# A change to a kernel

A Trainium2 kernel in raw Bass. Each change is traced through the code before it is run; then its result is given, and at the end why.

## The inputs

From the reference program:

~~~python
D_MODEL = 2048
BATCH = 1
SEQ = 256
DEPTH = 1
SSM_EXPAND = 2
SSM_D_INNER = SSM_EXPAND * D_MODEL
SSM_HEAD_DIM = 64
SSM_HEADS = SSM_D_INNER // SSM_HEAD_DIM
SSM_GROUPS = 8
SSM_HEADS_PER_GROUP = SSM_HEADS // SSM_GROUPS
SSM_STATE = 128
SSM_CONV = 4
SSM_CHUNK = 256
SSM_CONV_CH = SSM_D_INNER + 2 * SSM_GROUPS * SSM_STATE
ATT_HEAD_DIM = 64
ATT_HEADS = D_MODEL // (2 * ATT_HEAD_DIM)
ATT_QK = 2 * ATT_HEADS * ATT_HEAD_DIM
ATT_V = ATT_HEADS * 2 * ATT_HEAD_DIM
Q_BLOCK = 128
ROPE_THETA = 10000.0
FFN_HIDDEN = (((8 * D_MODEL + 2) // 3 + 255) // 256) * 256
IN_SIZES = (SSM_D_INNER, SSM_CONV_CH, SSM_HEADS, ATT_QK, ATT_QK, ATT_V, D_MODEL, D_MODEL)
IN_TOTAL = sum(IN_SIZES)
NORM_EPS = 1e-6
SUBLN_EPS = 1e-5
kernel_name = "hybrid_gated_ssd_diffattn_swiglu"
_drawn_inputs = setup_inputs
def setup_inputs(seed: int = 0) -> dict:
    key = jax.random.key(seed)
    ks = jax.random.split(key, 24)
    f32 = jnp.float32
    L = DEPTH
    def normal(k, shape, scale):
        return jax.random.normal(k, shape, f32) * scale
    dt0 = jnp.exp(jax.random.uniform(ks[5], (L, SSM_HEADS), f32, math.log(1e-3), math.log(1e-1)))
    return {
        'x': normal(ks[0], (BATCH, SEQ, D_MODEL), 1.0),
        'mix_norm_w': 1.0 + normal(ks[1], (L, D_MODEL), 0.02),
        'w_in': normal(ks[2], (L, D_MODEL, IN_TOTAL), D_MODEL ** -0.5),
        'conv_w': normal(ks[3], (L, SSM_CONV, SSM_CONV_CH), SSM_CONV ** -0.5),
        'conv_b': normal(ks[4], (L, SSM_CONV_CH), 0.02),
        'dt_bias': dt0 + jnp.log(-jnp.expm1(-dt0)),
        'a_log': jnp.log(jax.random.uniform(ks[6], (L, SSM_HEADS), f32, 1.0, 16.0)),
        'd_skip': 1.0 + normal(ks[7], (L, SSM_HEADS), 0.02),
        'ssm_norm_w': 1.0 + normal(ks[8], (L, SSM_D_INNER), 0.02),
        'w_ssm_proj': normal(ks[9], (L, SSM_D_INNER, D_MODEL), SSM_D_INNER ** -0.5),
        'q_norm_w': 1.0 + normal(ks[10], (L, ATT_HEAD_DIM), 0.02),
        'k_norm_w': 1.0 + normal(ks[11], (L, ATT_HEAD_DIM), 0.02),
        'lambda_q1': normal(ks[12], (L, ATT_HEAD_DIM), 0.1),
        'lambda_k1': normal(ks[13], (L, ATT_HEAD_DIM), 0.1),
        'lambda_q2': normal(ks[14], (L, ATT_HEAD_DIM), 0.1),
        'lambda_k2': normal(ks[15], (L, ATT_HEAD_DIM), 0.1),
        'subln_w': 1.0 + normal(ks[16], (L, 2 * ATT_HEAD_DIM), 0.02),
        'w_attn_proj': normal(ks[17], (L, ATT_V, D_MODEL), ATT_V ** -0.5),
        'w_out': normal(ks[18], (L, D_MODEL, D_MODEL), D_MODEL ** -0.5),
        'ffn_norm_w': 1.0 + normal(ks[19], (L, D_MODEL), 0.02),
        'w_ffn_gate': normal(ks[20], (L, D_MODEL, FFN_HIDDEN), D_MODEL ** -0.5),
        'w_ffn_up': normal(ks[21], (L, D_MODEL, FFN_HIDDEN), D_MODEL ** -0.5),
        'w_ffn_down': normal(ks[22], (L, FFN_HIDDEN, D_MODEL), FFN_HIDDEN ** -0.5),
    }
def setup_inputs(seed=0):
    import zlib
    import numpy as np
    out = dict(_drawn_inputs(seed))
    spreads = {}
    factors = {'conv_b': 4.219,
     'd_skip': 8.0,
     'ssm_norm_w': 5.824,
     'q_norm_w': 6.723,
     'k_norm_w': 7.165,
     'lambda_q2': 8.0,
     'subln_w': 7.018,
     'ffn_norm_w': 4.587}
    for name, (base, spread) in spreads.items():
        noise = np.random.default_rng([zlib.crc32(name.encode()), seed]).standard_normal(out[name].shape)
        drawn = base * np.exp(spread * noise) if base else spread * noise
        out[name] = __import__('jax').numpy.asarray(drawn.astype(out[name].dtype))
    for name, factor in factors.items():
        out[name] = (out[name] * factor).astype(out[name].dtype)
    return out
~~~

## The kernel

This version passes the check below. Parts that the changes do not touch are left out, as marked.

~~~python
from contextlib import ExitStack, contextmanager
import concourse.bass as bass
import numpy as np
from concourse import mybir
F32 = mybir.dt.float32
F32R = mybir.dt.float32r
BF16 = mybir.dt.bfloat16
ALU = mybir.AluOpType
ACT = mybir.ActivationFunctionType
AX = mybir.AxisListType.X
P = 128
T = 256
TT = T // P
D = 2048
KD = D // P
DI = 2 * D
KI = DI // P
HS = 64
HP = 64
G = 8
HG = HS // G
NS = 128
TAPS = 4
XBC = DI + 2 * G * NS
NA = 16
DH = 64
STARTED = 2
FF = 5632
KF = FF // P
CW = 512
CT = CW // P
UK = 2
RING = 4
LEAD = 4
UPC = KD // UK
WARM_START, WARM_TILE, WARM_UNIT = 8, 4, 3
H_STEPS = ((4, 5), (6,), (7,), (), (), (), (), ())
H_UNITS = ((2, 3), (4, 5), (6,), (7,), (), (), (), ())
X_PIECES = ((0, 1), (1, 2), (2, 4), (4, 6), (6, 8))
SETS = KD // (2 * UK)
SEVEN = 2
RAWS = 4 * SETS
PRODUCTS = ("P1", "P2", "P3", "P5", "P7", "P6", "P4")
FIRST7 = 4 * SEVEN
AFTER7 = FIRST7 + len(PRODUCTS)
OPERANDS = RAWS + len(PRODUCTS) - 4
RAW_SLOT = (0, 3, 2, 0, 1, 2, 3)
S1, S2, S3, S4 = 0, 1, 2, 3
COL_Z = 0
COL_X = DI
COL_BC = COL_X + DI
COL_DT = COL_X + XBC
COL_Q = COL_DT + HS
COL_K = COL_Q + D
COL_V = COL_K + D
COL_GS = COL_V + D
COL_GA = COL_GS + D
NORM_EPS = 1e-6
SUBLN_EPS = 1e-5
LAM_INIT = 0.8 - 0.6 * float(np.exp(-0.3 * 0))
MASKED = -1e30
MAX, SUM, INVERSE, RATIO, SQUARES, SCRATCH, RSTD, ATT_COLUMNS = 0, 4, 8, 12, 14, 16, 18, 32
C_ID, C_TRI, C_MASK_SL, C_MASK_QK, C_ROPE = 0, P, 2 * P, 3 * P, 4 * P
C_ALL = C_ROPE + TT * 2 * DH
R_CONV = 2 * (XBC // P)
R_MIX, R_BIAS = 0, KD
R_FFN, R_SSM = R_BIAS + XBC // P, R_BIAS + XBC // P + KD
R_SUB = R_SSM + KI
R_ALL = R_SUB + 1
# ... lines 70 to 72 left out
    row, col = np.arange(P)[:, None], np.arange(P)[None, :]
# ... lines 74 to 82 left out
        at = C_ROPE + t * 2 * DH
# ... lines 84 to 86 left out
    def __init__(self):
        self.base, self.n, self.slot = 0, 0, 0
    def step(self, k=1):
        self.n += k
        self.slot += k
        return self.base + self.n
    def now(self, k=0):
        return self.base + self.n + k
@contextmanager
def repeat(engine, times, counts):
    before = [t.n for t, _ in counts]
    with engine.Fori(0, times) as i:
        for (t, per), n in zip(counts, before):
            t.base, t.n = i * per + n, 0
        yield i
        for t, per in counts:
            assert t.n == per, (t.n, per)
    for (t, per), n in zip(counts, before):
        t.base, t.n = 0, n + times * per
def layer(nc, x, mix_norm_w, w_in, conv_w, conv_b, dt_bias, a_log, d_skip, ssm_norm_w, w_ssm_proj,
# ... lines 107 to 109 left out
    with ctx:
        base = -(-nc.sbuf_base // 64) * 64
        def at(name, kb, shape, dtype=F32):
            return nc.alloc_sbuf_tensor_at(name, shape, dtype, offset=base + int(kb * 1024))
        def sem(name):
            return ctx.enter_context(nc.semaphore(name))
        w_raw = at("w_raw", 0, [P, RING, UK, CW])
        w_hi = at("w_hi", 16, [P, RING, UK, CW], F32R)
        w_lo = at("w_lo", 32, [P, RING, UK, CW], F32R)
        h_hi = at("h_hi", 48, [P, KD, T], F32R)
        h_lo = at("h_lo", 64, [P, KD, T], F32R)
        x2T_hi = at("x2T_hi", 48, [P, KD, T], F32R)
        x2T_lo = at("x2T_lo", 64, [P, KD, T], F32R)
# ... lines 123 to 136 left out
        (x_ss, x_scratch, x_rstd, y_ss, y_scratch, y_scale, x2_sums, x2_scratch, x2_scale, lam_dots, lam_parts) = (
            small[:, TT * n:TT * (n + 1)] for n in range(11))
# ... lines 139 to 174 left out
        after = at("after", 201, [P, P])
# ... lines 176 to 190 left out
        x2 = at("x2", 183, [P, TT, D])
        a_hi = at("a_hi", 87, [P, KF, T], F32R)
        a_lo = at("a_lo", 131, [P, KF, T], F32R)
        gate_f = at("gate_f", 175, [P, TT, CW])
        up_f = at("up_f", 179, [P, TT, CW])
        x2_sq = at("x2_sq", 87, [P, TT, D])
        s_hi = at("s_hi", 199, [P, 4, UK, P], F32R)
        s_lo = at("s_lo", 203, [P, 4, UK, P], F32R)
        h_sum = at("h_sum", 175, [P, 2 * UK, T])
        s_sum = at("s_sum", 179, [P, 4, UK, P])
        out_row = at("out_row", 175, [P, 2, TT, CW])
        acs_dram = nc.dram_tensor("acs_scratch", (HS, T), F32, kind="Internal").ap()
        acc = [ctx.enter_context(nc.psum_tensor(f"acc{p}", [P, 2, CW], F32)) for p in range(2)]
        side = ctx.enter_context(nc.psum_tensor("side", [P, 4, CW], F32))
        raw_in = [sem(f"raw_in{r}") for r in range(RING)]
        hi_ready = sem("hi_ready")
        lo_ready = sem("lo_ready")
        mm_done = sem("mm_done")
        acc_free = [sem(f"acc_free{p}") for p in range(2)]
# ... lines 210 to 213 left out
        dve_step, pool_step = sem("dve_step"), sem("pool_step")
# ... lines 215 to 240 left out
        y_hi_ready, y_lo_ready, y_added = sem("y_hi_ready"), sem("y_lo_ready"), sem("y_added")
        m_ready, m_T, m_hi_ready, m_lo_ready = sem("m_ready"), sem("m_T"), sem("m_hi_ready"), sem("m_lo_ready")
        x2_in, x2_ready, x2_T, x2_hi_ready, x2_lo_ready = (sem(n) for n in (
            "x2_in", "x2_ready", "x2_T", "x2_hi_ready", "x2_lo_ready"))
        x2_ss, x2_rstd = sem("x2_ss"), sem("x2_rstd")
        s_summed, s_hi_ready, s_lo_ready = sem("s_summed"), sem("s_hi_ready"), sem("s_lo_ready")
        weights_summed, p1_ready, mids_free, gates_summed = (sem(n) for n in ("weights_summed", "p1_ready", "mids_free", "gates_summed"))
        gate_f_ready, a_ready, a_T, a_hi_ready, a_lo_ready = (sem(n) for n in (
            "gate_f_ready", "a_ready", "a_T", "a_hi_ready", "a_lo_ready"))
        early_rows, out_done_act = sem("early_rows"), sem("out_done_act")
        out_ready, out_done = sem("out_ready"), [sem(f"out_done{p}") for p in range(2)]
        block = ctx.enter_context(nc.Block())
        conv_rows = conv_w[0].rearrange("j (m p) -> (j m) p", p=P)
        @block.sync
        def _(sp):
            unit = Tally()
            def load(source, row_tile, col):
                r = unit.slot % RING
                if not (unit.n < RING and isinstance(unit.base, int)):
                    sp.wait_ge(lo_ready, unit.now(1 - RING))
                src = source[0, row_tile * P:(row_tile + UK) * P, bass.ds(col, CW)]
                sp.dma_start(w_raw[:, r], src.rearrange("(k p) n -> p k n", p=P)).then_inc(raw_in[r], 16)
                unit.step()
            def chunk(source, col, units=UPC):
                for u in range(units):
                    load(source, u * UK, col)
# ... lines 267 to 326 left out
            with repeat(sp, FF // CW, [(unit, OPERANDS)]) as i:
                for s in range(SETS):
# ... lines 329 to 333 left out
                    else:
                        for source, row in ((w_ffn_gate, first), (w_ffn_gate, second), (w_ffn_up, first), (w_ffn_up, second)):
                            load(source, row, i * CW)
            def store(c):
                for t in range(TT):
                    sp.wait_ge(out_ready, TT * c + t + 1)
                    sp.dma_start(out[0, t * P:(t + 1) * P, c * CW:(c + 1) * CW], out_row[:, c % 2, t]).then_inc(out_done[c % 2], 16)
            for c in range(D // CW):
                for u in range(KF // UK):
                    load(w_ffn_down, u * UK, c * CW)
                    if c and u == KF // UK // 2:
                        store(c - 1)
            c = D // CW - 1
            sp.wait_ge(out_ready, TT * c + 1)
            sp.dma_start(out[0, 0:P, c * CW:(c + 1) * CW], out_row[:, c % 2, 0]).then_inc(out_done[c % 2], 16)
            sp.wait_ge(out_ready, TT * c + 3)
            sp.dma_start(out[0, P:T, c * CW + CW // 2:(c + 1) * CW], out_row[:, c % 2, 1, CW // 2:CW]).then_inc(out_done[c % 2], 16)
            for p in range(2):
                sp.wait_ge(out_done[p], 16 * TT * D // CW // 2)
        @block.scalar
        def _(act):
# ... lines 355 to 363 left out
            def split_hi(extra=0, held=RING):
                s, r = unit.n - extra, unit.slot % RING
                act.wait_ge(raw_in[r], unit.base * (16 // RING) + 16 * (s // RING + 1))
                if not (isinstance(unit.base, int) and s < RING):
                    act.wait_ge(mm_done, unit.now(1 - held))
                nc.scalar.activation(w_hi[:, r], w_raw[:, r], ACT.Copy).then_inc(hi_ready, 1)
                unit.step()
            def chunk_done():
                act.wait_ge(mm_done, unit.now(-LEAD))
            def sums(p):
                return acc[p][:].rearrange("p b (n t) -> p (b n) t", t=T)
# ... lines 375 to 429 left out
            def side_columns():
                return side[:, 2:4].rearrange("p b (n t) -> p (b n) t", t=T)
            def conv_first_taps(source, tile, buf, n):
                return nc.scalar.activation(buf, source, ACT.Identity, bias=cols[:, bass.ds(tile + (R_BIAS + n), 1)],
                                            scale=taps[:, TAPS - 1, bass.ds(tile + n, 1)])
# ... lines 435 to 608 left out
            def product_hi(i):
                act.wait_ge(a_T, i + 1)
                nc.scalar.activation(a_hi[:, bass.ds(i * CT, CT)], side[:, 0:2].rearrange("p b (n t) -> p (b n) t", t=T),
                                     ACT.Copy).then_inc(a_hi_ready, 1)
            def operand_hi(i, at):
                if at == OPERANDS:
                    unit.slot = 0
                if FIRST7 <= at < AFTER7:
                    n = at - FIRST7
                    source = RAW_SLOT[n]
                    if n < 3:
                        act.wait_ge(raw_in[source], raw.now(RAWS // 2) * (16 // RING) + 16)
                    else:
                        act.wait_ge(weights_summed, i * 4 + (n - 2))
                else:
                    nth = at if at < FIRST7 else at - (OPERANDS - RAWS)
                    source = nth % RING
                    act.wait_ge(raw_in[source], raw.now(nth - source) * (16 // RING) + 16)
                held = RING if at < OPERANDS else (3, 3, 3, 7)[at - OPERANDS]
                act.wait_ge(mm_done, unit.now(1 - held))
                nc.scalar.activation(w_hi[:, unit.slot % RING], w_raw[:, source], ACT.Copy).then_inc(hi_ready, 1)
                unit.step()
            def ffn_pair(i, head):
                for at in range(OPERANDS):
                    operand_hi(i, at + LEAD)
                    if head and at == 1:
                        act.wait_ge(s_summed, 1)
                        nc.scalar.activation(s_hi[:], s_sum[:], ACT.Copy).then_inc(s_hi_ready, 1)
                    if head and at == 2:
                        residual_hi(3)
                    if head and at in (3, 4):
                        t = at - 3
                        nc.scalar.activation(x2_sq[:, t], x2[:, t], ACT.Square, accum_out=x2_sums[:, t:t + 1]).then_inc(x2_ss, 1)
                    if not head and at == 3:
                        product_hi(i - 1)
                    if at == FIRST7 + 1:
                        act.wait_ge(mm_done, unit.now(-LEAD - 1))
                        if not head:
                            act.wait_ge(a_ready, i)
                        nc.scalar.activation(gate_f[:, 0], side[:, 2], ACT.Copy).then_inc(p1_ready, 1)
                    if at == AFTER7 + 1:
                        if head:
                            act.wait_ge(x2_rstd, 1)
                        act.wait_ge(gates_summed, i + 1)
                        nc.scalar.activation(gate_f[:, 0], gate_f[:, 0], ACT.Silu, scale=x2_scale[:, 0:1])
                        nc.scalar.activation(up_f[:, 1], up_f[:, 1], ACT.Silu, scale=x2_scale[:, 1:2]).then_inc(gate_f_ready, 1)
                raw.step(RAWS)
            raw = Tally()
            raw.n = unit.n - LEAD
            ffn_pair(0, True)
            with repeat(act, FF // CW - 1, [(unit, OPERANDS), (raw, RAWS)]) as i:
                ffn_pair(i + 1, False)
            for n in range(4 * (KF // UK) - LEAD):
                split_hi(unit.n - LEAD - n - raw.n)
                if n == 2:
                    product_hi(FF // CW - 1)
            c = D // CW - 1
            act.wait_ge(out_ready, TT * c + 2)
            nc.scalar.dma_start(out[0, P:T, c * CW:c * CW + CW // 2], out_row[:, c % 2, 1, 0:CW // 2]).then_inc(out_done_act, 16)
            act.wait_ge(out_done_act, 16)
        @block.vector
        def _(dve):
            unit, own = Tally(), Tally()
            def link(instruction):
                instruction.then_inc(dve_step, 1)
                dve.wait_ge(dve_step, own.step())
            def split_lo():
                r = unit.slot % RING
                dve.wait_ge(hi_ready, unit.now(1))
                nc.vector.tensor_tensor(w_lo[:, r], w_raw[:, r], w_hi[:, r].bitcast(F32), ALU.subtract).then_inc(lo_ready, 1)
                unit.step()
            def chunk_done():
                dve.wait_ge(mm_done, unit.now(-LEAD))
            def sums(p):
                return acc[p][:].rearrange("p b (n t) -> p (b n) t", t=T)
            nc.vector.memset(ones[:], 1.0).then_inc(ones_ready, 1)
# ... lines 685 to 727 left out
            def per_head(tile):
                return tile.rearrange("p t (h d) -> p t h d", d=DH)
# ... lines 730 to 771 left out
            def side_columns():
                return side[:, 2:4].rearrange("p b (n t) -> p (b n) t", t=T)
# ... lines 774 to 1035 left out
            def product_lo(i):
                dve.wait_ge(a_hi_ready, i + 1)
                cut = bass.ds(i * CT, CT)
                nc.vector.tensor_tensor(a_lo[:, cut], side[:, 0:2].rearrange("p b (n t) -> p (b n) t", t=T),
                                        a_hi[:, cut].bitcast(F32), ALU.subtract).then_inc(a_lo_ready, 1)
# ... lines 1041 to 1060 left out
            def weights_sum(at, one, other):
                return nc.vector.tensor_tensor(w_raw[:, at], w_raw[:, one], w_raw[:, other], ALU.add).then_inc(weights_summed, 1)
            def ffn_pair(i, head):
                for at in range(OPERANDS):
                    operand_lo(at + LEAD)
                    if head and at == 0:
                        stationary_sums()
                    if head and at == 2:
                        dve.wait_ge(s_hi_ready, 1)
                        nc.vector.tensor_tensor(s_lo[:], s_sum[:], s_hi[:].bitcast(F32), ALU.subtract).then_inc(s_lo_ready, 1)
                    if head and at == 3:
                        residual_lo(D // CW - 1)
                    if not head and at == 3:
                        product_lo(i - 1)
                    if at == FIRST7 - LEAD:
                        dve.wait_ge(raw_in[1], raw.now(RAWS // 2) * (16 // RING) + 16)
                        weights_sum(0, 0, 1)
                    if at == FIRST7 - LEAD + 2:
                        weights_sum(1, 1, 2)
                        dve.wait_ge(weights_summed, i * 4 + 2)
                        weights_sum(2, 0, 2)
                    if at == FIRST7 - LEAD + 3:
                        dve.wait_ge(weights_summed, i * 4 + 3)
                        weights_sum(3, 2, 3)
                    if at == AFTER7 - 2:
                        dve.wait_ge(mm_done, unit.now(-LEAD))
                        dve.wait_ge(p1_ready, i + 1)
                        if not head:
                            dve.wait_ge(a_T, i)
                        link(nc.vector.tensor_tensor(up_f[:, 0], side[:, 1], gate_f[:, 0], ALU.subtract))
                        link(nc.vector.tensor_tensor(up_f[:, 1], up_f[:, 0], side[:, 3], ALU.subtract))
                    if at == AFTER7 - 1:
                        nc.vector.tensor_tensor(up_f[:, 0], side[:, 0], up_f[:, 0], ALU.add)
                        nc.vector.tensor_tensor(gate_f[:, 1], side[:, 0], up_f[:, 1], ALU.add).then_inc(mids_free, 1)
                    if at == AFTER7:
                        dve.wait_ge(mm_done, unit.now(1 - LEAD))
                        nc.vector.tensor_tensor(gate_f[:, 0], acc[0][:, 0], gate_f[:, 0], ALU.add)
                        nc.vector.tensor_tensor(up_f[:, 1], acc[0][:, 1], up_f[:, 1], ALU.subtract).then_inc(gates_summed, 1)
                        dve.wait_ge(gates_summed, i + 1)
                        nc.vector.sem_inc(acc_free[0], 1)
                    if at == OPERANDS - 2:
                        dve.wait_ge(mm_done, unit.now(1 - LEAD))
                        dve.wait_ge(mids_free, i + 1)
                        nc.vector.tensor_tensor(up_f[:, 0], acc[1][:, 0], up_f[:, 0], ALU.add)
                        link(nc.vector.tensor_tensor(gate_f[:, 1], acc[1][:, 1], gate_f[:, 1], ALU.add))
                        nc.vector.sem_inc(acc_free[1], 1)
                if head:
                    dve.wait_ge(x2_rstd, 1)
                dve.wait_ge(gate_f_ready, i + 1)
                nc.vector.scalar_tensor_tensor(out=up_f[:, 0], in0=up_f[:, 0], scalar=x2_scale[:, 0:1], in1=gate_f[:, 0],
                                               op0=ALU.mult, op1=ALU.mult)
                nc.vector.scalar_tensor_tensor(out=up_f[:, 1], in0=gate_f[:, 1], scalar=x2_scale[:, 1:2], in1=up_f[:, 1],
                                               op0=ALU.mult, op1=ALU.mult).then_inc(a_ready, 1)
                raw.step(RAWS)
            raw = Tally()
            raw.n = unit.n - LEAD
            ffn_pair(0, True)
            with repeat(dve, FF // CW - 1, [(unit, OPERANDS), (raw, RAWS), (own, 3)]) as i:
                ffn_pair(i + 1, False)
            for c in range(D // CW):
                final = c == D // CW - 1
                for u in range(KF // UK - (LEAD if final else 0)):
                    split_lo()
                    if c == 0 and u == 3:
                        product_lo(FF // CW - 1)
                if final:
                    dve.wait_ge(out_done[c % 2], 16 * TT)
                    dve.wait_ge(early_rows, 1)
                    for first, last in ((0, 0), (0, CW // 2), (CW // 2, CW)):
                        t = 1 if last else 0
                        if last == CW // 2:
                            dve.wait_ge(mm_done, unit.now(0))
                        part = slice(first, last if t else CW)
                        nc.vector.tensor_tensor(out_row[:, c % 2, t, part], acc[c % 2][:, t, part],
                                                x2[:, t, c * CW + first:c * CW + (last if t else CW)], ALU.add).then_inc(out_ready, 1)
                    continue
                dve.wait_ge(mm_done, unit.now(-LEAD))
                if c >= 2:
                    dve.wait_ge(out_done[c % 2], 16 * TT)
                cut = slice(c * CW, (c + 1) * CW)
                for t in range(TT):
                    nc.vector.tensor_tensor(out_row[:, c % 2, t], acc[c % 2][:, t], x2[:, t, cut], ALU.add).then_inc(out_ready, 1)
                dve.wait_ge(out_ready, TT * (c + 1))
                nc.vector.sem_inc(acc_free[c % 2], 1)
        @block.gpsimd
        def _(pool):
            own = Tally()
            def rsqrt(out, mean_of, sums_at, tmp, eps):
                n = sums_at.shape[1]
                nc.gpsimd.tensor_tensor(tmp, sums_at, constant[1 / mean_of][:, 0:n], ALU.mult).then_inc(pool_step, 1)
                pool.wait_ge(pool_step, own.step())
                nc.gpsimd.tensor_tensor(tmp, tmp, constant[eps][:, 0:n], ALU.add).then_inc(pool_step, 1)
                pool.wait_ge(pool_step, own.step())
                return nc.gpsimd.tensor_tensor(out, tmp, power[:, 0:n], ALU.pow)
            pool.wait_ge(ones_ready, 1)
            nc.gpsimd.affine_select(ident, ones[:], [[-1, P]], ALU.is_equal, 0.0, base=0, channel_multiplier=1).then_inc(ident_ready, 1)
            constant = {}
            for n, value in enumerate((1 / D, 1 / DH, 1 / (2 * DH), 1 / CW, NORM_EPS, SUBLN_EPS)):
                constant[value] = pool_constants[:, n]
                nc.gpsimd.memset(constant[value], value)
            nc.gpsimd.memset(power, -0.5).then_inc(pool_step, 1)
            pool.wait_ge(pool_step, own.step())
            for t in range(TT):
# ... lines 1164 to 1179 left out
            def tail(g):
                pool.wait_ge(y_squared, g + 1)
                rsqrt(y_scale, CW, y_ss, y_scratch, SUBLN_EPS).then_inc(y_rstd, 1)
# ... lines 1183 to 1186 left out
            def group(g):
# ... lines 1188 to 1198 left out
                last.then_inc(skip_ready, 1)
            pool.wait_ge(const_in, 16)
            pool.wait_ge(acs_ready, 2)
            pool.dma_start(acs_dram[:], acsT[:]).then_inc(acs_out, 16)
            pool.wait_ge(acs_out, 16)
            loads(0)
            group(0)
            with repeat(pool, G - 1, [(own, 2)]) as i:
                pool.wait_ge(decay_exp, i * 2 + 2)
                loads(i + 1)
                tail(i)
                group(i + 1)
            tail(G - 1)
            pool.wait_ge(x2_ss, TT)
            rsqrt(x2_scale, D, x2_sums, x2_scratch, NORM_EPS).then_inc(x2_rstd, 1)
        @block.tensor
        def _(pe):
            unit, pair = Tally(), Tally()
            def rows_unit(p, k0, stat_hi, stat_lo, first, last):
                r = unit.slot % RING
                pe.wait_ge(lo_ready, unit.step())
                for kk in range(UK):
                    for t in range(TT):
                        cut = slice(t * P, (t + 1) * P)
                        for n, (a, w) in enumerate(((stat_hi, w_hi), (stat_hi, w_lo), (stat_lo, w_hi))):
                            done = nc.tensor.matmul(acc[p][:, t], a[:, k0 + kk, cut], w[:, r, kk], start=first and kk == n == 0,
                                                    stop=last and kk == UK - 1 and n == 2)
                done.then_inc(mm_done, 1)
            def chunk(p, hi, lo, units=UPC, between=None):
                pe.wait_ge(acc_free[p], pair.now(1))
                for u in range(units):
                    rows_unit(p, u * UK, hi, lo, u == 0, u == units - 1)
                    if between is not None:
                        between(u)
                if p:
                    pair.step()
            def transpose(out_at, in_):
                return nc.tensor.transpose(out_at, in_, ident)
            def keep_warm(times):
                for _ in range(times):
                    nc.tensor.matmul(acc[1][:, 0, 0:P], ones[:], ones[:], start=True, stop=True)
# ... lines 1240 to 1273 left out
            def vectors_between(u):
                if u == 4:
                    vector_columns()
# ... lines 1277 to 1410 left out
            def tail_between(g):
                def between(u):
                    if u in (2, 3):
                        y_products(g, u - 2)
                return between
# ... lines 1416 to 1453 left out
            def last_columns(u):
                if u == 0:
                    y_columns(G - 1)
# ... lines 1457 to 1465 left out
            def ssm_between(c):
                def between(u):
                    if c and u == 3:
                        merged_columns(c - 1)
                return between
# ... lines 1471 to 1490 left out
            for c in range(D // CW):
                chunk(c % 2, m_hi, m_lo, between=out_between(c))
            def products_columns(i):
                pe.wait_ge(a_ready, i + 1)
                pe.wait_ge(mids_free, i + 1)
                for n in range(CT):
                    for t in range(TT):
                        at_col = (n % 2) * T + t * P
                        last = transpose(side[:, n // 2, at_col:at_col + P], up_f[:, t, n * P:(n + 1) * P])
                last.then_inc(a_T, 1)
            def one_product(out_at, hi_of, lo_of, first, last):
                r = unit.slot % RING
                pe.wait_ge(lo_ready, unit.step())
                for kk in range(UK):
                    for n, (a, w) in enumerate(((hi_of(kk), w_hi), (hi_of(kk), w_lo), (lo_of(kk), w_hi))):
                        done = nc.tensor.matmul(out_at, a, w[:, r, kk], start=first and kk == n == 0, stop=last and kk == UK - 1 and n == 2)
                done.then_inc(mm_done, 1)
            def seven_products():
                k = 2 * UK * SEVEN
                def block(n, t):
                    cut = slice(t * P, (t + 1) * P)
                    return [lambda kk, x=x: x[:, k + n * UK + kk, cut] for x in (x2T_hi, x2T_lo)]
                def sums(n):
                    return [lambda kk, s=s: s[:, n, kk] for s in (s_hi, s_lo)]
                one_product(side[:, 2], *block(0, 0), True, True)
                one_product(acc[0][:, 0], *block(1, 0), False, False)
                one_product(acc[1][:, 0], *sums(S4), False, False)
                one_product(side[:, 0], *sums(S1), True, True)
                one_product(side[:, 3], *sums(S3), True, True)
                one_product(side[:, 1], *sums(S2), True, True)
                one_product(acc[0][:, 1], *block(1, 1), False, False)
            def ffn_pair(i, head):
                unit.slot = 0
                for s in range(SETS):
                    if s == SEVEN:
                        if head:
                            pe.wait_ge(s_lo_ready, 1)
                            pe.wait_ge(x2_lo_ready, 4)
                        else:
                            pe.wait_ge(a_lo_ready, i)
                        seven_products()
                        continue
                    for p in range(2):
                        if s == 0:
                            pe.wait_ge(acc_free[p], pair.now(1))
                        for n in range(2):
                            rows_unit(p, 2 * UK * s + UK * n, x2T_hi, x2T_lo, s == n == 0, s == SETS - 1 and n == 1)
                            if head and s == 0 and p == 0 and n == 1:
                                residual_columns(3)
                            if not head and s == 0 and p == 1 and n == 0:
                                products_columns(i - 1)
                pair.step()
            pe.wait_ge(x2_lo_ready, 3)
            ffn_pair(0, True)
            with repeat(pe, FF // CW - 1, [(unit, OPERANDS), (pair, 1)]) as i:
                ffn_pair(i + 1, False)
            unit.slot = 0
            def last_ffn(u):
                if u == 2:
                    products_columns(FF // CW - 1)
                if u == KF // UK - 3:
                    pe.wait_ge(a_lo_ready, FF // CW)
            def final_unit(p, k0, stat_hi, stat_lo):
                r = unit.slot % RING
                pe.wait_ge(lo_ready, unit.step())
                for t in range(TT):
                    cut = slice(t * P, (t + 1) * P)
                    for kk in range(UK):
                        for n, (a, w) in enumerate(((stat_hi, w_hi), (stat_hi, w_lo), (stat_lo, w_hi))):
                            done = nc.tensor.matmul(acc[p][:, t], a[:, k0 + kk, cut], w[:, r, kk], start=False, stop=kk == UK - 1 and n == 2)
                    if t == 0:
                        done.then_inc(early_rows, 1)
                done.then_inc(mm_done, 1)
            pe.wait_ge(a_lo_ready, FF // CW - 1)
            chunk(0, a_hi, a_lo, KF // UK, between=last_ffn)
            chunk(1, a_hi, a_lo, KF // UK)
            chunk(0, a_hi, a_lo, KF // UK)
            pe.wait_ge(acc_free[1], pair.now(1))
            for u in range(KF // UK - 1):
                rows_unit(1, u * UK, a_hi, a_lo, u == 0, False)
            final_unit(1, KF - UK, a_hi, a_lo)
            pair.step()
def kernel(**inputs):
    import concourse.bacc as bacc
    from concourse.bass_utils import run_bass_kernel_spmd
    nc = bacc.Bacc("TRN2", target_bir_lowering=False, num_devices=1)
    names = ("x", "mix_norm_w", "w_in", "conv_w", "conv_b", "dt_bias", "a_log", "d_skip", "ssm_norm_w", "w_ssm_proj",
             "q_norm_w", "k_norm_w", "lambda_q1", "lambda_k1", "lambda_q2", "lambda_k2", "subln_w", "w_attn_proj",
             "w_out", "ffn_norm_w", "w_ffn_gate", "w_ffn_up", "w_ffn_down")
    arrays = {f"in_{n}": np.ascontiguousarray(inputs[n]) for n in names}
    arrays["in_consts"] = constants()
    aps = [nc.dram_tensor(n, a.shape, F32, kind="ExternalInput").ap() for n, a in arrays.items()]
    out = nc.dram_tensor("out", (1, T, D), F32, kind="ExternalOutput").ap()
    layer(nc, *aps, out)
    result = run_bass_kernel_spmd(nc, [arrays], core_ids=[0])
    return result.results[0]["out"]
~~~

## The check

Each version is built for the chip and then run in the instruction-level simulator with its race detector on. The run must end, and the outputs must be finite and agree with the reference within bounds. A version can fail by a data race, a semaphore race, a deadlock, NaN or inf, wrong values, a read of memory that it has not written, or a refusal by the build. The simulator fills memory that was never written with NaN and refuses most reads of bytes that still belong to an earlier tile. The race detector takes semaphore waits and drains, with what follows from them, as order. Queue order serves between TensorE's matmuls and transposes, except in the row-tile case below; on another engine it does not order a compute instruction's write after an earlier compute instruction's read, whatever the distance. It also counts as data races, when nothing orders them, two engines on one PSUM bank and 32-partition quadrant, reads included; two matmuls from different row tiles of one tiling mode into one bank and quadrant; and two Pool instructions in which different Q7 cores both read or both write the same 16 partitions, the cores being counted from each operand's start partition. A wait on an engine's compute instruction covers its earlier compute instructions. Most reads of SBUF or PSUM bytes last written under another tensor's name are refused, padding included.

## Change 1, to the kernel above

~~~diff
--- before.py
+++ after.py
@@ -46,6 +46,13 @@
 OPERANDS = RAWS + len(PRODUCTS) - 4
 RAW_SLOT = (0, 3, 2, 0, 1, 2, 3)
 S1, S2, S3, S4 = 0, 1, 2, 3
+DOWN_SETS = KF // (2 * UK)
+DOWN_ORDER = ((0, 1, 3, 5, 2, 7, 4, 8, 6, 9, 10), (0, 2, 1, 4, 3, 6, 5, 8, 7, 9, 10))
+DOWN_SEVENS = ((2, 4, 6), (2, 4, 6, 8))
+DOWN = [(g, s, n) for g in range(2) for s in DOWN_ORDER[g] for n in range(len(PRODUCTS) if s in DOWN_SEVENS[g] else 4)]
+FIRST_DOWN = 4 * DOWN_SETS + 3 * len(DOWN_SEVENS[0])
+SEVENTH = [(g, s) for g in range(2) for s in DOWN_ORDER[g] if s in DOWN_SEVENS[g]]
+PLAIN_UNITS = UPC * (7 * D // CW + 2 * G) + 3 * UPC * D // CW
 COL_Z = 0
 COL_X = DI
 COL_BC = COL_X + DI
@@ -198,6 +205,14 @@
         s_lo = at("s_lo", 203, [P, 4, UK, P], F32R)
         h_sum = at("h_sum", 175, [P, 2 * UK, T])
         s_sum = at("s_sum", 179, [P, 4, UK, P])
+        down_s_hi = at("down_s_hi", 48, [P, 4, 4, UK, P], F32R)
+        down_s_lo = at("down_s_lo", 64, [P, 4, 4, UK, P], F32R)
+        down_h_sum = at("down_h_sum", 199, [P, 2 * UK, T])
+        down_s_sum = at("down_s_sum", 203, [P, 4, UK, P])
+        p1_row = at("p1_row", 199, [P, CW])
+        v_sum = at("v_sum", 201, [P, CW])
+        y_sums = at("y_sums", 203, [P, CW])
+        p5_sum = at("p5_sum", 205, [P, CW])
         out_row = at("out_row", 175, [P, 2, TT, CW])
         acs_dram = nc.dram_tensor("acs_scratch", (HS, T), F32, kind="Internal").ap()
         acc = [ctx.enter_context(nc.psum_tensor(f"acc{p}", [P, 2, CW], F32)) for p in range(2)]
@@ -244,7 +259,7 @@
             "x2_in", "x2_ready", "x2_T", "x2_hi_ready", "x2_lo_ready"))
         x2_ss, x2_rstd = sem("x2_ss"), sem("x2_rstd")
         s_summed, s_hi_ready, s_lo_ready = sem("s_summed"), sem("s_hi_ready"), sem("s_lo_ready")
-        weights_summed, p1_ready, mids_free, gates_summed = (sem(n) for n in ("weights_summed", "p1_ready", "mids_free", "gates_summed"))
+        third_summed, weights_summed, p1_ready, mids_free, gates_summed = (sem(n) for n in ("third_summed", "weights_summed", "p1_ready", "mids_free", "gates_summed"))
         gate_f_ready, a_ready, a_T, a_hi_ready, a_lo_ready = (sem(n) for n in (
             "gate_f_ready", "a_ready", "a_T", "a_hi_ready", "a_lo_ready"))
         early_rows, out_done_act = sem("early_rows"), sem("out_done_act")
@@ -338,11 +353,20 @@
                 for t in range(TT):
                     sp.wait_ge(out_ready, TT * c + t + 1)
                     sp.dma_start(out[0, t * P:(t + 1) * P, c * CW:(c + 1) * CW], out_row[:, c % 2, t]).then_inc(out_done[c % 2], 16)
-            for c in range(D // CW):
-                for u in range(KF // UK):
-                    load(w_ffn_down, u * UK, c * CW)
-                    if c and u == KF // UK // 2:
-                        store(c - 1)
+            for g in range(2):
+                for position, s in enumerate(DOWN_ORDER[g]):
+                    first, second = 2 * UK * s, 2 * UK * s + UK
+                    one, other = 2 * g * CW, 2 * g * CW + CW
+                    if s in DOWN_SEVENS[g]:
+                        for row, col in ((first, one), (first, other), (second, other), (second, one)):
+                            load(w_ffn_down, row, col)
+                        unit.n += OPERANDS - RAWS
+                    else:
+                        for row, col in ((first, one), (second, one), (first, other), (second, other)):
+                            load(w_ffn_down, row, col)
+                    if g and position in (3, 5):
+                        store((position - 3) // 2)
+            store(2)
             c = D // CW - 1
             sp.wait_ge(out_ready, TT * c + 1)
             sp.dma_start(out[0, 0:P, c * CW:(c + 1) * CW], out_row[:, c % 2, 0]).then_inc(out_done[c % 2], 16)
@@ -618,8 +642,10 @@
                     source = RAW_SLOT[n]
                     if n < 3:
                         act.wait_ge(raw_in[source], raw.now(RAWS // 2) * (16 // RING) + 16)
+                    elif n == 4:
+                        act.wait_ge(third_summed, i * 16 + 16)
                     else:
-                        act.wait_ge(weights_summed, i * 4 + (n - 2))
+                        act.wait_ge(weights_summed, i * 3 + (1, 0, 2, 3)[n - 3])
                 else:
                     nth = at if at < FIRST7 else at - (OPERANDS - RAWS)
                     source = nth % RING
@@ -658,10 +684,35 @@
             ffn_pair(0, True)
             with repeat(act, FF // CW - 1, [(unit, OPERANDS), (raw, RAWS)]) as i:
                 ffn_pair(i + 1, False)
-            for n in range(4 * (KF // UK) - LEAD):
-                split_hi(unit.n - LEAD - n - raw.n)
-                if n == 2:
+            def down_hi(n):
+                g, s, m = DOWN[n]
+                loads = 4 * (g * DOWN_SETS + DOWN_ORDER[g].index(s))
+                source = m
+                if s in DOWN_SEVENS[g]:
+                    nth = FF // CW + SEVENTH.index((g, s))
+                    source = RAW_SLOT[m]
+                    if m == 4:
+                        act.wait_ge(third_summed, 16 * nth + 16)
+                    if m in (3, 5, 6):
+                        act.wait_ge(weights_summed, 3 * nth + (1, 0, 2, 3)[m - 3])
+                act.wait_ge(raw_in[source], (raw.n + loads) * (16 // RING) + 16)
+                act.wait_ge(mm_done, unit.now(1 - RING))
+                nc.scalar.activation(w_hi[:, unit.slot % RING], w_raw[:, source], ACT.Copy).then_inc(hi_ready, 1)
+                unit.step()
+            def down_sums_hi(j):
+                act.wait_ge(s_summed, j + 2)
+                nc.scalar.activation(down_s_hi[:, j], down_s_sum[:], ACT.Copy).then_inc(s_hi_ready, 1)
+            for n in range(LEAD, len(DOWN)):
+                down_hi(n)
+                g, s, m = DOWN[n]
+                if n == 6:
                     product_hi(FF // CW - 1)
+                if (g, s, m) in ((0, 1, 1), (0, 3, 1), (0, 5, 1), (1, 0, 1)):
+                    down_sums_hi(((0, 1), (0, 3), (0, 5), (1, 0)).index((g, s)))
+                if s == DOWN_SEVENS[g][-1] and m == len(PRODUCTS) - 1:
+                    act.wait_ge(mm_done, unit.now(-LEAD))
+                    act.wait_ge(s_lo_ready, 4 + g)
+                    nc.scalar.activation(p1_row[:], side[:, 2], ACT.Copy).then_inc(p1_ready, 1)
             c = D // CW - 1
             act.wait_ge(out_ready, TT * c + 2)
             nc.scalar.dma_start(out[0, P:T, c * CW:c * CW + CW // 2], out_row[:, c % 2, 1, 0:CW // 2]).then_inc(out_done_act, 16)
@@ -1076,11 +1127,10 @@
                         dve.wait_ge(raw_in[1], raw.now(RAWS // 2) * (16 // RING) + 16)
                         weights_sum(0, 0, 1)
                     if at == FIRST7 - LEAD + 2:
-                        weights_sum(1, 1, 2)
-                        dve.wait_ge(weights_summed, i * 4 + 2)
+                        dve.wait_ge(third_summed, i * 16 + 16)
                         weights_sum(2, 0, 2)
                     if at == FIRST7 - LEAD + 3:
-                        dve.wait_ge(weights_summed, i * 4 + 3)
+                        dve.wait_ge(weights_summed, i * 3 + 2)
                         weights_sum(3, 2, 3)
                     if at == AFTER7 - 2:
                         dve.wait_ge(mm_done, unit.now(-LEAD))
@@ -1117,23 +1167,28 @@
             ffn_pair(0, True)
             with repeat(dve, FF // CW - 1, [(unit, OPERANDS), (raw, RAWS), (own, 3)]) as i:
                 ffn_pair(i + 1, False)
-            for c in range(D // CW):
-                final = c == D // CW - 1
-                for u in range(KF // UK - (LEAD if final else 0)):
-                    split_lo()
-                    if c == 0 and u == 3:
-                        product_lo(FF // CW - 1)
-                if final:
-                    dve.wait_ge(out_done[c % 2], 16 * TT)
-                    dve.wait_ge(early_rows, 1)
-                    for first, last in ((0, 0), (0, CW // 2), (CW // 2, CW)):
-                        t = 1 if last else 0
-                        if last == CW // 2:
-                            dve.wait_ge(mm_done, unit.now(0))
-                        part = slice(first, last if t else CW)
-                        nc.vector.tensor_tensor(out_row[:, c % 2, t, part], acc[c % 2][:, t, part],
-                                                x2[:, t, c * CW + first:c * CW + (last if t else CW)], ALU.add).then_inc(out_ready, 1)
-                    continue
+            def down_lo(n):
+                g, s, m = DOWN[n]
+                source = RAW_SLOT[m] if s in DOWN_SEVENS[g] else m
+                r = unit.slot % RING
+                dve.wait_ge(hi_ready, unit.now(1))
+                nc.vector.tensor_tensor(w_lo[:, r], w_raw[:, source], w_hi[:, r].bitcast(F32), ALU.subtract).then_inc(lo_ready, 1)
+                unit.step()
+            def down_sums(j):
+                s = DOWN_SEVENS[1][j]
+                dve.wait_ge(a_lo_ready, s + 1)
+                k = 2 * UK * s
+                link(nc.vector.tensor_tensor(down_h_sum[:], a_hi[:, k:k + 2 * UK].bitcast(F32), a_lo[:, k:k + 2 * UK].bitcast(F32), ALU.add))
+                a11, a21, a12, a22 = (down_h_sum[:, UK * n:UK * (n + 1), P * t:P * (t + 1)] for n in range(2) for t in range(TT))
+                nc.vector.tensor_tensor(down_s_sum[:, S3], a11, a21, ALU.subtract)
+                link(nc.vector.tensor_tensor(down_s_sum[:, S1], a21, a22, ALU.subtract))
+                link(nc.vector.tensor_tensor(down_s_sum[:, S2], a11, down_s_sum[:, S1], ALU.subtract))
+                nc.vector.tensor_tensor(down_s_sum[:, S4], a12, down_s_sum[:, S2], ALU.subtract).then_inc(s_summed, 1)
+            def down_sums_lo(j):
+                dve.wait_ge(s_hi_ready, j + 2)
+                nc.vector.tensor_tensor(down_s_lo[:, j], down_s_sum[:], down_s_hi[:, j].bitcast(F32), ALU.subtract).then_inc(s_lo_ready, 1)
+                dve.wait_ge(s_lo_ready, j + 2)
+            def out_rows(c):
                 dve.wait_ge(mm_done, unit.now(-LEAD))
                 if c >= 2:
                     dve.wait_ge(out_done[c % 2], 16 * TT)
@@ -1142,6 +1197,65 @@
                     nc.vector.tensor_tensor(out_row[:, c % 2, t], acc[c % 2][:, t], x2[:, t, cut], ALU.add).then_inc(out_ready, 1)
                 dve.wait_ge(out_ready, TT * (c + 1))
                 nc.vector.sem_inc(acc_free[c % 2], 1)
+            def combined(g, part):
+                one, other = (slice((2 * g + p) * CW, (2 * g + p + 1) * CW) for p in range(2))
+                if part == 0:
+                    dve.wait_ge(mm_done, unit.now(-LEAD))
+                    dve.wait_ge(p1_ready, FF // CW + g + 1)
+                    link(nc.vector.tensor_tensor(v_sum[:], side[:, 1], p1_row[:], ALU.subtract))
+                    link(nc.vector.tensor_tensor(y_sums[:], v_sum[:], side[:, 3], ALU.subtract))
+                if part == 1:
+                    nc.vector.tensor_tensor(v_sum[:], side[:, 0], v_sum[:], ALU.add)
+                    link(nc.vector.tensor_tensor(p5_sum[:], side[:, 0], y_sums[:], ALU.add))
+                    nc.vector.sem_inc(mids_free, 1)
+                if part == 2:
+                    nc.vector.tensor_tensor(x2[:, 0, one], x2[:, 0, one], p1_row[:], ALU.add)
+                    link(nc.vector.tensor_tensor(x2[:, 1, one], x2[:, 1, one], y_sums[:], ALU.subtract))
+                if part == 3:
+                    nc.vector.tensor_tensor(x2[:, 0, other], x2[:, 0, other], v_sum[:], ALU.add)
+                    link(nc.vector.tensor_tensor(x2[:, 1, other], x2[:, 1, other], p5_sum[:], ALU.add))
+            for n in range(LEAD, len(DOWN)):
+                down_lo(n)
+                g, s, m = DOWN[n]
+                nth = FF // CW + (SEVENTH.index((g, s)) if s in DOWN_SEVENS[g] else 0)
+                if s in DOWN_SEVENS[g] and m == 0:
+                    dve.wait_ge(raw_in[1], (raw.n + 4 * (g * DOWN_SETS + DOWN_ORDER[g].index(s))) * (16 // RING) + 16)
+                    weights_sum(0, 0, 1)
+                if s in DOWN_SEVENS[g] and m == 2:
+                    dve.wait_ge(third_summed, 16 * nth + 16)
+                    weights_sum(2, 0, 2)
+                if s in DOWN_SEVENS[g] and m == 3:
+                    dve.wait_ge(weights_summed, 3 * nth + 2)
+                    weights_sum(3, 2, 3)
+                if n == 7:
+                    product_lo(FF // CW - 1)
+                for j, (first, last) in enumerate((((0, 1, 0), (0, 1, 2)), ((0, 3, 0), (0, 3, 2)), ((0, 5, 0), (0, 5, 2)),
+                                                   ((1, 0, 0), (1, 0, 2)))):
+                    if (g, s, m) == first:
+                        down_sums(j)
+                    if (g, s, m) == last:
+                        down_sums_lo(j)
+                if s == (9, 7)[g] and m == 3:
+                    combined(g, 0)
+                if s == (10, 9)[g] and m < 3:
+                    combined(g, m + 1)
+                if n - LEAD in (FIRST_DOWN - 3, FIRST_DOWN - 1):
+                    out_rows((n - LEAD - FIRST_DOWN + 3) // 2)
+            dve.wait_ge(mm_done, unit.now(-2))
+            cut = slice(2 * CW, 3 * CW)
+            dve.wait_ge(out_done[0], 16 * TT)
+            for t in range(TT):
+                nc.vector.tensor_tensor(out_row[:, 0, t], acc[0][:, t], x2[:, t, cut], ALU.add).then_inc(out_ready, 1)
+            c = D // CW - 1
+            dve.wait_ge(out_done[1], 16 * TT)
+            dve.wait_ge(early_rows, 1)
+            for first, last in ((0, 0), (0, CW // 2), (CW // 2, CW)):
+                t = 1 if last else 0
+                if last == CW // 2:
+                    dve.wait_ge(mm_done, unit.now(0))
+                part = slice(first, last if t else CW)
+                nc.vector.tensor_tensor(out_row[:, 1, t, part], acc[1][:, t, part],
+                                        x2[:, t, c * CW + first:c * CW + (last if t else CW)], ALU.add).then_inc(out_ready, 1)
         @block.gpsimd
         def _(pool):
             own = Tally()
@@ -1211,6 +1325,21 @@
             tail(G - 1)
             pool.wait_ge(x2_ss, TT)
             rsqrt(x2_scale, D, x2_sums, x2_scratch, NORM_EPS).then_inc(x2_rstd, 1)
+            def third_weights_sum(i):
+                pool.wait_ge(pool_step, own.now())
+                pool.wait_ge(weights_summed, i * 3 + 1)
+                pool.wait_ge(raw_in[2], i * (16 // RING * RAWS) + (16 // RING * (PLAIN_UNITS + RAWS // 2) + 16))
+                nc.gpsimd.tensor_tensor(y_scratch, y_ss, y_ss, ALU.mult).then_inc(pool_step, 1)
+                own.step()
+                pool.dma_start(w_raw[:, 1], w_raw[:, 2], accum_op=ALU.add).then_inc(third_summed, 16)
+            third_weights_sum(0)
+            with repeat(pool, FF // CW - 1, [(own, 1)]) as i:
+                third_weights_sum(i + 1)
+            raws = PLAIN_UNITS + RAWS * FF // CW
+            for nth, (g, s) in enumerate(SEVENTH):
+                pool.wait_ge(weights_summed, 3 * (FF // CW + nth) + 1)
+                pool.wait_ge(raw_in[2], (raws + 4 * (g * DOWN_SETS + DOWN_ORDER[g].index(s))) * (16 // RING) + 16)
+                pool.dma_start(w_raw[:, 1], w_raw[:, 2], accum_op=ALU.add).then_inc(third_summed, 16)
         @block.tensor
         def _(pe):
             unit, pair = Tally(), Tally()
@@ -1505,19 +1634,18 @@
                     for n, (a, w) in enumerate(((hi_of(kk), w_hi), (hi_of(kk), w_lo), (lo_of(kk), w_hi))):
                         done = nc.tensor.matmul(out_at, a, w[:, r, kk], start=first and kk == n == 0, stop=last and kk == UK - 1 and n == 2)
                 done.then_inc(mm_done, 1)
-            def seven_products():
-                k = 2 * UK * SEVEN
+            def seven_products(k, stationary, tables, first=True, last=True):
                 def block(n, t):
                     cut = slice(t * P, (t + 1) * P)
-                    return [lambda kk, x=x: x[:, k + n * UK + kk, cut] for x in (x2T_hi, x2T_lo)]
+                    return [lambda kk, x=x: x[:, k + n * UK + kk, cut] for x in stationary]
                 def sums(n):
-                    return [lambda kk, s=s: s[:, n, kk] for s in (s_hi, s_lo)]
-                one_product(side[:, 2], *block(0, 0), True, True)
+                    return [lambda kk, s=s: s[:, n, kk] for s in tables]
+                one_product(side[:, 2], *block(0, 0), first, last)
                 one_product(acc[0][:, 0], *block(1, 0), False, False)
                 one_product(acc[1][:, 0], *sums(S4), False, False)
-                one_product(side[:, 0], *sums(S1), True, True)
-                one_product(side[:, 3], *sums(S3), True, True)
-                one_product(side[:, 1], *sums(S2), True, True)
+                one_product(side[:, 0], *sums(S1), first, last)
+                one_product(side[:, 3], *sums(S3), first, last)
+                one_product(side[:, 1], *sums(S2), first, last)
                 one_product(acc[0][:, 1], *block(1, 1), False, False)
             def ffn_pair(i, head):
                 unit.slot = 0
@@ -1528,7 +1656,7 @@
                             pe.wait_ge(x2_lo_ready, 4)
                         else:
                             pe.wait_ge(a_lo_ready, i)
-                        seven_products()
+                        seven_products(2 * UK * SEVEN, (x2T_hi, x2T_lo), (s_hi, s_lo))
                         continue
                     for p in range(2):
                         if s == 0:
@@ -1545,11 +1673,6 @@
             with repeat(pe, FF // CW - 1, [(unit, OPERANDS), (pair, 1)]) as i:
                 ffn_pair(i + 1, False)
             unit.slot = 0
-            def last_ffn(u):
-                if u == 2:
-                    products_columns(FF // CW - 1)
-                if u == KF // UK - 3:
-                    pe.wait_ge(a_lo_ready, FF // CW)
             def final_unit(p, k0, stat_hi, stat_lo):
                 r = unit.slot % RING
                 pe.wait_ge(lo_ready, unit.step())
@@ -1562,14 +1685,30 @@
                         done.then_inc(early_rows, 1)
                 done.then_inc(mm_done, 1)
             pe.wait_ge(a_lo_ready, FF // CW - 1)
-            chunk(0, a_hi, a_lo, KF // UK, between=last_ffn)
-            chunk(1, a_hi, a_lo, KF // UK)
-            chunk(0, a_hi, a_lo, KF // UK)
-            pe.wait_ge(acc_free[1], pair.now(1))
-            for u in range(KF // UK - 1):
-                rows_unit(1, u * UK, a_hi, a_lo, u == 0, False)
-            final_unit(1, KF - UK, a_hi, a_lo)
-            pair.step()
+            for g in range(2):
+                for position, s in enumerate(DOWN_ORDER[g]):
+                    k = 2 * UK * s
+                    if s in DOWN_SEVENS[g]:
+                        first, last = s == DOWN_SEVENS[g][0], s == DOWN_SEVENS[g][-1]
+                        if first:
+                            pe.wait_ge(a_lo_ready, FF // CW)
+                            pe.wait_ge(mids_free, FF // CW + g)
+                        j = DOWN_SEVENS[1].index(s)
+                        pe.wait_ge(s_lo_ready, j + 2)
+                        seven_products(k, (a_hi, a_lo), (down_s_hi[:, j], down_s_lo[:, j]), first, last)
+                        continue
+                    for p in range(2):
+                        if position == 0:
+                            pe.wait_ge(acc_free[p], pair.now(1))
+                        for n in range(2):
+                            ends = position == DOWN_SETS - 1 and n == 1
+                            if g and p and ends:
+                                final_unit(1, k + UK, a_hi, a_lo)
+                            else:
+                                rows_unit(p, k + UK * n, a_hi, a_lo, position == n == 0, ends)
+                            if g == position == 0 and p and n == 0:
+                                products_columns(FF // CW - 1)
+                pair.step()
 def kernel(**inputs):
     import concourse.bacc as bacc
     from concourse.bass_utils import run_bass_kernel_spmd
~~~

### Trace

1. Hunks in order.
- Constants: DOWN_SETS, DOWN_ORDER, DOWN_SEVENS, DOWN, FIRST_DOWN, SEVENTH, PLAIN_UNITS.
- SBUF: down_s_hi (48), down_s_lo (64), down_h_sum and p1_row (199), v_sum (201), down_s_sum and y_sums (203), p5_sum (205).
- Semaphore third_summed.
- SP: w_ffn_down loads in set order; stores moved.
- ACT: operand_hi waits renumbered from 4 to 3 sums; down_hi, down_sums_hi, p1_row copy.
- DVE: sum of slots 1 and 2 removed; down_lo, down_sums, combined, out_rows and a new tail.
- Pool: accumulating DMA `w_raw[:, 1] += w_raw[:, 2]`.
- PE: seven_products takes parameters; the down phase runs over sets and accumulates in side.

2. Counts. KF = 44, so DOWN_SETS = 11. Group 0 has 44 + 9 = 53 units and group 1 has 44 + 12 = 56, 109 in all, with FIRST_DOWN = 53. Group 0 indices: set 0 at 0-3, 1 at 4-7, 3 at 8-11, 5 at 12-15, 2 at 16-22, 7 at 23-26, 4 at 27-33, 8 at 34-37, 6 at 38-44, 9 at 45-48, 10 at 49-52. Group 1: set 0 at 53-56, 2 at 57-63, and so on, with 8 at 90-96, 7 at 97-100, 9 at 101-104, 10 at 105-108.
PLAIN_UNITS = 8*44 + 96 = 448. The projections give 40 chunks of 8, then 64 + 32 + 32 units, also 448. After the FFN, raws = 448 + 176 = 624.

3. Do SP reloads overwrite a raw slot early? After a seven starting at N, `unit.n` is N+7. The loads wait for lo_ready N+4, N+5, N+6, N+7. The last slot readers are products 3, 4, 5, 6, and the DVE sums precede those. Closed by `sp.wait_ge(lo_ready, unit.now(1 - RING))`.

4. Is the Pool DMA ordered? It waits for weights_summed 3i+1, which follows DVE's read of slot 1 and its raw_in[1] wait, and for raw_in[2]. For i = 0 that target is 4*(448+8)+16 = 1840, equal to ACT's raw count. Its first consumer in slot 1 is product 4, behind `third_summed, i * 16 + 16`. Accumulation on the Pool queue is SWDGE, which the Trainium skill's DMA page requires for it. The small Pool multiply writes y_scratch after the x2 rsqrt's pool_step waits, which cover tail(G-1). Closed.

5. Algebra. Products: P1=a11B11, P2=a12B21, P3=S4*B22, P5=S1(B11+B12), P7=S3(B12+B22), P6=S2(B11+B12+B22), P4=a22*(all four). P6-P1+P5+P3 gives a11B12+a12B22. Y=P6-P1-P7 equals a22(B11+B12+B22)-a21B11, so P4-Y gives the lower left block and P5+Y the lower right. `combined` adds P1, subtracts Y, and adds the other two to x2. The values hold.

6. PSUM. The first seven of each group starts all four side banks and later ones accumulate. Transposes into side[:, 0:2] come after unit 2; PE then waits for a_lo_ready 11 before unit 16. ACT reads bank 2 at n = 44 with mm_done through unit 40; P1 ended at 38 and bank 2 is idle. DVE reads at n = 48 with units through 44 done. Group 1's first seven waits for mids_free 12, raised in part 1. out_rows(0) at n = 54 has units through 50 done, and out_rows(1) at n = 56 has units through 52; PE waits on acc_free. No bank conflict or cycle shows here.

7. Overlays. down_h_sum is first written at n = 4, after hi 4, hence after down unit 0 and every FFN read of s_hi. down_s_hi over x2T_hi is equally late. p1_row waits for s_lo_ready 4 or 5. v_sum, y_sums and p5_sum are written before being read under their own names. down_sums(3) at n = 53 follows the links at 50 and 51. `dve.wait_ge(s_lo_ready, j + 2)` closes DVE's own read of down_s_sum.

8. Is DVE's own write after its own read ordered in a down seven? Take set 2 of group 0, n = 16. down_lo reads `w_raw[:, source]` with source 0, increments lo_ready to the base plus 17, and steps. The next lines are `dve.wait_ge(raw_in[1], ...)` and `weights_sum(0, 0, 1)`, which writes w_raw[:, 0]. SP issued the slot 1 load after a lo_ready target three units before this subtraction's, so raw_in[1] cannot imply that the n = 16 subtraction finished. The n = 16 hi_ready wait came before the subtraction. No lo_ready wait by DVE stands between them.

9. The same question at m = 2, n = 18. down_lo reads w_raw[:, 2]. DVE then waits for third_summed 16*11+16 = 192 and writes w_raw[:, 2]. That DMA depends on sum(0), issued at n = 16, and on raw_in[2]; neither depends on the n = 18 subtraction. The removed `dve.wait_ge(weights_summed, i * 4 + 2)` followed a DVE sum issued after the corresponding lo, so it covered that read; the replacement does not.

10. Does anything else cover these? Queue order does not count under the check for a DVE write after an earlier DVE read. ACT's hi waits look back four units, so hi_ready 19 implies only early lows. For the FFN pairs, operand_lo is left out and may hold a self-wait, so nothing is concluded there. down_lo is printed in full and has none.

11. Tail: `dve.wait_ge(mm_done, unit.now(-2))` covers unit 106, the last into acc[0]; final_unit writes acc[1]. out_done[0] reaches 32 from store(0), so the wait for 32 is right. SP's final count stays at 64 for each parity.

12. Weighing: sums, counts, banks and overlays close. What remains is DVE overwriting w_raw[:, 0] at n = 16, and w_raw[:, 2] at n = 18, after its own unfenced subtraction reads. It is met on every schedule, as a race report and not as bad numbers. Doubt remains because FFN code such as the up_f[:, 1] read and later rewrite also shows no printed wait, which only the unseen operand_lo could supply. The forecast is a data race.

Verdict before the run: it fails with a data race (chance of passing: 42 in 100).

### Result

The version passed the check. It also gave the right result on a Trainium2 chip.

## Why change 1 passed

A near version failed with a data race:

~~~text
PsumBankConflict: PSUM bank conflict (core 0): DVE READ(side) and the earlier PE WRITE(side) both use PSUM bank 5, partitions 0-31, and nothing orders them: the earlier instruction is PE instruction #8675 and engine DVE is only synchronized with PE instructions through #8663.
Prior Instruction I-12023 :  PE Matmult out=[dt.float32@side_set+512:[[2048, 128], [1, 512]]] in=[dt.float32r@w_hi_50_set+3584:[[4096, 128], [1, 512]], dt.float32r@down_s_lo_130_set+2432:[[4096, 128], [1, 128]]] start_tensor_calc=False stop_tensor_calc=True tile_size=(128, 128) tile_position=(0, 0)  update:S[mm_done]++1
[cut]
~~~

From that version to this one:

~~~diff
--- before.py
+++ after.py
@@ -48,5 +48,5 @@
 S1, S2, S3, S4 = 0, 1, 2, 3
 DOWN_SETS = KF // (2 * UK)
-DOWN_ORDER = ((0, 1, 3, 2, 5, 4, 7, 6, 8, 9, 10), (0, 2, 1, 4, 3, 6, 5, 8, 7, 9, 10))
+DOWN_ORDER = ((0, 1, 3, 5, 2, 7, 4, 8, 6, 9, 10), (0, 2, 1, 4, 3, 6, 5, 8, 7, 9, 10))
 DOWN_SEVENS = ((2, 4, 6), (2, 4, 6, 8))
 DOWN = [(g, s, n) for g in range(2) for s in DOWN_ORDER[g] for n in range(len(PRODUCTS) if s in DOWN_SEVENS[g] else 4)]
@@ -708,6 +708,6 @@
                 if n == 6:
                     product_hi(FF // CW - 1)
-                if (g, s, m) in ((0, 1, 1), (0, 3, 1), (0, 2, 1), (1, 0, 1)):
-                    down_sums_hi(((0, 1), (0, 3), (0, 2), (1, 0)).index((g, s)))
+                if (g, s, m) in ((0, 1, 1), (0, 3, 1), (0, 5, 1), (1, 0, 1)):
+                    down_sums_hi(((0, 1), (0, 3), (0, 5), (1, 0)).index((g, s)))
                 if s == DOWN_SEVENS[g][-1] and m == len(PRODUCTS) - 1:
                     act.wait_ge(mm_done, unit.now(-LEAD))
@@ -1230,5 +1230,5 @@
                 if n == 7:
                     product_lo(FF // CW - 1)
-                for j, (first, last) in enumerate((((0, 1, 0), (0, 1, 2)), ((0, 3, 0), (0, 3, 2)), ((0, 2, 0), (0, 2, 2)),
+                for j, (first, last) in enumerate((((0, 1, 0), (0, 1, 2)), ((0, 3, 0), (0, 3, 2)), ((0, 5, 0), (0, 5, 2)),
                                                    ((1, 0, 0), (1, 0, 2)))):
                     if (g, s, m) == first:
@@ -1236,6 +1236,8 @@
                     if (g, s, m) == last:
                         down_sums_lo(j)
-                if s == (8, 7)[g]:
-                    combined(g, m)
+                if s == (9, 7)[g] and m == 3:
+                    combined(g, 0)
+                if s == (10, 9)[g] and m < 3:
+                    combined(g, m + 1)
                 if n - LEAD in (FIRST_DOWN - 3, FIRST_DOWN - 1):
                     out_rows((n - LEAD - FIRST_DOWN + 3) // 2)
~~~

The riskiest new access is `side[:, 1]`, read by DVE in `combined(g, 0)` soon after PE filled it. The near version called `combined(g, m)` during set 8 in group 0 and set 7 in group 1. In its group 0 order, set 6 took down units 34 to 40 and set 8 began at n = 41. `dve.wait_ge(mm_done, unit.now(-LEAD))` then covered units through 37, while `side[:, 3]` ended at unit 38 and `side[:, 1]` at 39.

The message fits. `side_set+512` is `side[:, 1]`. Offset 2432 in `down_s_lo` is table 2, S2, `kk` 1, hence set 6. Instructions #8663 and #8675 lie 12 matmuls apart, two products of six. The PSUM page states that TensorE and VectorE may not meet on one bank and quadrant.

Now group 0 runs set 6 at units 38 to 44, and `if s == (9, 7)[g] and m == 3:` places the read at n = 48, covered through 44. In group 1 it is at n = 100, covered through 96, and set 8 ends there. The later `mids_free` increment, which PE awaits, keeps group 1's first seven off the banks.

The DVE rewrites of `w_raw[:, 0]` and `w_raw[:, 2]` after a DVE read drew no report. No printed wait explains that.

The trace in hindsight. The forecast was wrong. Steps 8 to 10 found no wait between `down_lo` and `weights_sum(0, 0, 1)` or `weights_sum(2, 0, 2)`, and step 12 called a report certain "on every schedule". Their semaphore counts recount correctly, and the stated check says queue order does not cover a DVE write after an earlier read, yet the run reported nothing. The detector therefore did not treat these in-place sums as step 12 assumed; which rule exempts them is not shown.

A warning was printed: `gate_f[:, 1]` is computed from `up_f[:, 1]` at `AFTER7 - 1`, and `up_f[:, 1]` is rewritten at `AFTER7`. Step 12 saw the resemblance but still ranked the race first. The pass does not prove these rewrites ordered on the chip in general.

Step 6 closed the real PSUM risk correctly: n = 48 gives completion through 44. It gave no such count for the group 1 read at n = 100.

To carry over. When a reader leads PE by a fixed `LEAD`, count the last unit that writes each PSUM bank against the unit the wait really covers, for each group's order.
